# A change to a kernel

A Trainium2 kernel in raw Bass. Each change is traced through the code before it is run; then its result is given, and at the end why.

## The inputs

From the reference program:

~~~python
D_MODEL = 1024
BATCH = 1
SEQ = 256
DEPTH = 2
N_MEM = 256
HEAD_DIM = 64
ROT_DIM = HEAD_DIM // 4
ROPE_THETA = 500000.0
MEM_HEADS = 4
MEM_WIDTH = MEM_HEADS * HEAD_DIM
MIX_WIDTH = D_MODEL
PRIMARY_WIDTH = MIX_WIDTH - MEM_WIDTH
NSA_HEADS = PRIMARY_WIDTH // HEAD_DIM
NSA_KV_GROUPS = 3
NSA_GROUP_SIZE = NSA_HEADS // NSA_KV_GROUPS
NSA_KV_WIDTH = NSA_KV_GROUPS * HEAD_DIM
CMP_BLOCK = 32
CMP_STRIDE = 16
CMP_HIDDEN = 256
SEL_BLOCK = 64
SEL_TOPK = 16
WINDOW = 512
Q_BLOCK = 64
NSA_IN = PRIMARY_WIDTH + 6 * NSA_KV_WIDTH + 3 * NSA_HEADS + MEM_WIDTH
RWKV_HEADS = PRIMARY_WIDTH // HEAD_DIM
DECAY_LORA = 64
AAA_LORA = 64
GATE_LORA = 128
RWKV_SHIFT_W = 3 * PRIMARY_WIDTH + DECAY_LORA + AAA_LORA + GATE_LORA
RWKV_IN = RWKV_SHIFT_W + MEM_WIDTH
RWKV_GN_EPS = HEAD_DIM * 1e-5
FFN_HIDDEN = ((8 * D_MODEL + 3 * 256 - 1) // (3 * 256)) * 256
NORM_EPS = 1e-6
NEG = -1e30
FORCE = 1e6
kernel_name = 'hybrid_nsa_rwkv7_memory_trunk'
~~~

The reference program's inputs, by name, type and shape:

~~~text
x: float32 [1, 256, 1024]
mem: float32 [1, 256, 1024]
positions: int32 [1, 256]
mem_norm_g: float32 [1024]
w_mem_kv: float32 [1024, 512]
pre_mix_g: float32 [2, 1024]
post_mix_g: float32 [2, 1024]
pre_ffn_g: float32 [2, 1024]
post_ffn_g: float32 [2, 1024]
w_out: float32 [2, 1024, 1024]
w_ffn_in: float32 [2, 1024, 5632]
w_ffn_out: float32 [2, 2816, 1024]
nsa_w_in: float32 [1, 1024, 2212]
nsa_gate_b: float32 [1, 36]
nsa_cmp_pos_k: float32 [1, 32, 64]
nsa_cmp_pos_v: float32 [1, 32, 64]
nsa_cmp_k_w1: float32 [1, 2048, 256]
nsa_cmp_k_w2: float32 [1, 256, 64]
nsa_cmp_v_w1: float32 [1, 2048, 256]
nsa_cmp_v_w2: float32 [1, 256, 64]
rwkv_w_in: float32 [1, 1024, 2816]
rwkv_mu: float32 [1, 2560]
rwkv_w0: float32 [1, 768]
rwkv_w2: float32 [1, 64, 768]
rwkv_a0: float32 [1, 768]
rwkv_a2: float32 [1, 64, 768]
rwkv_g2: float32 [1, 128, 768]
rwkv_k_k: float32 [1, 768]
rwkv_k_a: float32 [1, 768]
rwkv_r_k: float32 [1, 12, 64]
rwkv_ln_g: float32 [1, 768]
rwkv_ln_b: float32 [1, 768]
~~~

## The kernel

This version passes the check below. Parts that the changes do not touch are left out, as marked.

~~~python
from contextlib import ExitStack
import numpy as np
import concourse.bass as bass
from concourse import mybir
ALU = mybir.AluOpType
ACT = mybir.ActivationFunctionType
AX = mybir.AxisListType
F32 = mybir.dt.float32
F32R = mybir.dt.float32r
I32 = mybir.dt.int32
P = 128
D = 1024
SEQ = 256
TT = SEQ // P
KD = D // P
HD = 64
MEM_HEADS = 4
MEM_W = MEM_HEADS * HD
PRIM = D - MEM_W
HEADS = PRIM // HD
GROUPS = 3
KVW = GROUPS * HD
ROT = HD // 4
HALF = ROT // 2
ROPE_THETA = 500000.0
CMP_BLOCK = 32
CMP_STRIDE = 16
CMP_HIDDEN = 256
NCMP = (SEQ - CMP_BLOCK) // CMP_STRIDE + 1
CJ = CMP_BLOCK * HD // P
GATES = 3 * HEADS
LORA = 64
GLORA = 128
SHIFT_W = 3 * PRIM + 2 * LORA + GLORA
NSA_IN = PRIM + 6 * KVW + GATES + MEM_W
RWKV_IN = SHIFT_W + MEM_W
FFN = ((8 * D + 3 * 256 - 1) // (3 * 256)) * 256
FC = 256
NFC = FFN // FC
KF = FFN // P
FT = PRIM // P
EPS = 1e-6
GN_EPS = HD * 1e-5
NEG = -1e30
SCALE = float(HD) ** -0.5
KAPPA = float(np.exp(-0.5))
BLK = 16
O_KC, O_VC, O_KS, O_VS, O_KW, O_VW, O_G, O_MQ = (
    PRIM, PRIM + KVW, PRIM + 2 * KVW, PRIM + 3 * KVW, PRIM + 4 * KVW, PRIM + 5 * KVW,
    PRIM + 6 * KVW, PRIM + 6 * KVW + GATES)
A_MEMG, A_PREMIX, A_PREFFN, A_POSK, A_POSV = 0, 8, 24, 40, 56
NA = 72
B_MU, B_W0, B_A0, B_KK, B_KA, B_RK, B_LNG, B_LNB = 0, 20, 26, 32, 38, 44, 50, 56
NB = 62
MAGIC = 12582912.0
TURN = [6.28125, 2029.0 / 2**20, 2 * np.pi - 6.28125 - 2029.0 / 2**20]
RAW, SPL = 5, 3
SLOTS = 3
PIECE = 2048
def weight_pieces(w_mem_kv, nsa_w_in, w1k, w1v, w_out, w_ffn_in, w_ffn_out, rwkv_w_in):
    out, start = [], {}
    def kt_view(w):
        return w.rearrange("(k p) n -> p k n", p=P)
# ... lines 64 to 74 left out
    for layer in range(2):
# ... lines 76 to 90 left out
RWKV_ORDER = [9, 3, 4, 5, 0, 1, 2, 6, 7, 8, 10]
def trunk(nc, x, mem, positions, mem_norm_g, w_mem_kv, pre_mix_g, post_mix_g, pre_ffn_g, post_ffn_g,
# ... lines 93 to 95 left out
    pieces, first = weight_pieces(w_mem_kv, nsa_w_in[0], nsa_cmp_k_w1[0], nsa_cmp_v_w1[0], w_out,
                                  w_ffn_in, w_ffn_out, rwkv_w_in[0])
    NPIECES = len(pieces)
    with ExitStack() as ctx:
        ARENA = (nc.sbuf_base + 127) // 128 * 128
        ROOM = nc.sbuf_usable_end - ARENA
        base = [0]
        def at(offset, name, shape, dt=F32):
            n = 4 * int(np.prod(shape[1:]))
            assert offset + n <= ROOM, (name, offset, n)
            return nc.alloc_sbuf_tensor_at(name, shape, dt, offset=ARENA + offset)
        def put(name, shape, dt=F32):
            n = 4 * int(np.prod(shape[1:]))
            t = at(base[0], name, shape, dt)
            base[0] += (n + 31) // 32 * 32
            return t
        raw = put("w_raw", [P, RAW, PIECE])
        w_hi = put("w_hi", [P, SPL, PIECE], F32R)
        w_lo = put("w_lo", [P, SPL, PIECE], F32R)
        h = put("h", [P, TT, D])
        o_xh = base[0]
        xh = put("x_hi", [P, KD, SEQ], F32R)
        o_xl = base[0]
        xl = put("x_lo", [P, KD, SEQ], F32R)
        o_hn = base[0]
        hn = put("hn", [P, TT, D])
        gain = put("post_gain", [P, D])
        mkv = put("mem_kv", [P, TT, 2 * MEM_W])
        mkT = put("mem_kT", [P, 2, SEQ])
        mqT = put("mem_qT", [P, 2, SEQ])
# ... lines 126 to 142 left out
        PH = base[0]
# ... lines 144 to 155 left out
        KC = at(o, "cmp_inT", [P, 2 * GROUPS, SEQ])
        sc = at(o, "block_scores", [P, TT, HEADS, NCMP])
        o += 6144
        KB = CJ * GROUPS * NCMP
# ... lines 160 to 188 left out
        rtq = at(PH + 4 * TT * NSA_IN + 12288, "rope_tmp_q", [P, 4, TT, HEADS, HALF])
        hh = at(PH, "hidden_hi", [P, KF, SEQ], F32R)
        hl = at(PH + 4 * KF * SEQ, "hidden_lo", [P, KF, SEQ], F32R)
        o = PH + 8 * KF * SEQ
        sg = at(o, "silu", [P, 2, SEQ])
        hid = at(o + 2048, "hidden", [P, 2, SEQ])
        A6 = 4 * FT * SEQ
        C6 = 4 * FT * TT * (P + 1) + 16
        rT, k_T, aT, kkT, gT = (at(PH + A6 * i, n, [P, FT, SEQ]) for i, n in enumerate(
            ("rT", "kT_rwkv", "aT", "kkT", "out_gateT")))
        y_tok = at(PH + 3 * A6, "y_tok", [P, TT, PRIM])
        o = PH + 5 * A6
        o_v = o
# ... lines 202 to 220 left out
        lora = at(o_hn, "lora_w2_a2", [P, PRIM])
        wg = at(o_hn + 6144, "lora_in", [P, 2, SEQ])
        g2 = at(o_hn + 3072, "gate_w2", [P, PRIM])
        gsq = at(o_hn + 4096, "gn_squares", [P, PRIM])
        def pair_buffers(s):
            if s == 0:
                spots = [o_xh, o_xh + 2048, o_xh + 4096, o_xl, o_xl + 2048, o_xl + 4096, o_hn]
            else:
                spots = [o_v + 2048 * i for i in range(6)] + [o_hn + 2048]
            n = f"_{'ab'[s]}"
            half = spots[6]
            return dict(
                DA=at(spots[0], "D_Arb" + n, [P, 2, 2, P]), KR=at(spots[1], "Aak_Ark" + n, [P, 2, 2, P]),
                T=at(spots[2], "Dt_Et" + n, [P, 2, 2, P]), S2=at(spots[3], "pow2" + n, [P, 2, 2, P]),
                S4=at(spots[4], "pow4" + n, [P, 2, 2, P]),
                R=at(spots[5], "R" + n, [P, 2, P]), S8=at(half, "pow8" + n, [P, 2, P]),
                U=[at(half + 1024 + 512 * i, f"U{i}" + n, [P, 2, HD]) for i in range(2)])
        PB = [pair_buffers(s) for s in range(2)]
        sm1 = at(o_hn, "scores_1", [P, SLOTS, 2, SEQ])
        pT1 = at(o_xl, "probsT_1", [P, SLOTS, 4, P])
        SM, PT = [sm, sm1], [pT, pT1]
        psum = ctx.enter_context(nc.psum_tensor("ps", [P, 8, 512], F32))
        def sem(name):
            return ctx.enter_context(nc.semaphore(name))
        landed = [sem(f"w_landed{i}") for i in range(RAW)]
        hi_done = sem("w_hi_done")
        lo_done = sem("w_lo_done")
        used = sem("w_used")
# ... lines 249 to 270 left out
            sem("b_sc"), sem("b_sub"), sem("b_exp"), sem("b_p"), sem("b_tp"), sem("b_pt"))
        a_sc, a_max, a_exp, a_coef, a_p, a_tp, a_ptA, a_ptD, a_pv, a_hi, a_lo = (
            sem("a_sc"), sem("a_max"), sem("a_exp"), sem("a_coef"), sem("a_p"), sem("a_tp"), sem("a_ptA"),
            sem("a_ptD"), sem("a_pv"), sem("a_hi"), sem("a_lo"))
        p_acc, p_sq, p_tmp, p_rms, p_h = (
            sem("p_acc"), sem("p_sq"), sem("p_tmp"), sem("p_rms"), sem("p_h"))
        up_silu, up_mul, up_hi, up_lo = (
            sem("up_silu"), sem("up_mul"), sem("up_hi"), sem("up_lo"))
        in_lora, fm_out, shifted, shb_zero = sem("in_lora"), sem("fm_out"), sem("shifted"), sem("shift_zero")
        l_act, z_mm, a_mm, z_ev, a_ev = sem("lora_act"), sem("z_mm"), sem("a_mm"), sem("z_ev"), sem("a_ev")
        g_mm, g_ev, cs_ok, ex_ok = sem("g_mm"), sem("g_ev"), sem("sums_ok"), sem("exps_ok")
        kk_ok, sq_ok, ss_mm, ss_ev, ss_rt, kn_ok = (
            sem("kk_ok"), sem("sq_ok"), sem("ss_mm"), sem("ss_ev"), sem("ss_rt"), sem("kn_ok"))
        r_ok, rk_ok, bo_mm, bo_ev, bk_ok, ar_ok, tk_mm, tk_ev = (
# ... lines 285 to 294 left out
        def raw_view(i):
            src = pieces[i]
            return raw[:, i % RAW, 0:src.shape[1] * src.shape[2]].rearrange("p (k n) -> p k n", k=src.shape[1])
        def size(i):
            src = pieces[i]
            return src.shape[1] * src.shape[2]
        def kt_of(buf, i, k):
            src = pieces[i]
            n = src.shape[2]
            return buf[:, i % SPL, k * n:(k + 1) * n]
        land_value, count = [], [0] * RAW
        for i in range(NPIECES):
            count[i % RAW] += 16
            land_value.append(count[i % RAW])
        GEMM_ACC = [2, 3, 6, 7]
        NORM_COL = [A_MEMG, A_PREMIX, A_PREFFN, A_PREMIX + 8, A_PREFFN + 8]
        def rows(queue, dst, r, src):
            n = int(np.prod(src.shape)) // P
            v = src if len(src.shape) == 1 else src.rearrange("a b -> (a b)")
            queue.dma_start(dst[r:r + n, :], v.rearrange("(r p) -> r p", p=P)).then_inc(in_vec, 16)
        LOADS_A = [(rowsA, A_MEMG, mem_norm_g), (rowsA, A_PREMIX, pre_mix_g), (rowsA, A_PREFFN, pre_ffn_g),
                   (rowsA, A_POSK, nsa_cmp_pos_k[0]), (rowsA, A_POSV, nsa_cmp_pos_v[0])]
        LOADS_B = [(rowsB, B_MU, rwkv_mu[0]), (rowsB, B_W0, rwkv_w0[0]), (rowsB, B_A0, rwkv_a0[0]),
                   (rowsB, B_KK, rwkv_k_k[0]), (rowsB, B_KA, rwkv_k_a[0]), (rowsB, B_RK, rwkv_r_k[0]),
                   (rowsB, B_LNG, rwkv_ln_g[0]), (rowsB, B_LNB, rwkv_ln_b[0])]
        N_VEC = len(LOADS_A) + len(LOADS_B)
        @block.sync
        def _(sp):
            def load_piece(i):
                if i >= RAW:
                    sp.wait_ge(lo_done, i - RAW + 1)
                sp.dma_start(raw_view(i), pieces[i]).then_inc(landed[i % RAW], 16)
            sp.dma_start(hn[:], mem[0].rearrange("(t p) d -> p t d", p=P)).then_inc(in_mem, 16)
            for item in LOADS_B:
                rows(sp, *item)
# ... lines 330 to 338 left out
        def rows_of(head):
            return slice(HD * (head % 2), HD * (head % 2) + HD)
        nsa_units = [(f, e, t, "nsa") for f in range(FT) for e in range(2) for t in range(TT)]
        mem_units = [(f, e, t, "mem") for f in range(FT, KD) for e in range(2) for t in range(TT)]
        UNITS = [nsa_units + mem_units, mem_units]
        UBASE = [0, len(nsa_units + mem_units)]
        FBASE = [0, KD - FT]
        SC_BANK, PT_BANK = (0, 1, 4), (2, 3, 5)
        LAG_T, LAG_V = 3, 5
        def branches(unit):
            return (2, unit[2] + 1) if unit[3] == "nsa" else (1, TT)
        TURNS = ([("dup", j) for j in range(6)] + [("q", f) for f in range(FT)]
                 + [("dup", j) for j in range(6, 12)] + [("mq", 0), ("mq", 1), ("mk", 0), ("mk", 1)])
        NTURN = len(TURNS) // 2
        PE_STEPS = ["gram", "sq2", "r2", "sq4", "r3", "sq8", "j", "f", "z", "f2", "uj", "f4", "uf", "uf2", "uf4", "y", "s"]
        DVE_STEPS = ["Dt", "D", "Et", "K", "R2", "R3", "J", "Z", "U1", "U2", "U3", "U"]
        ACT_STEPS = ["S2", "S4", "S8", "F", "F2", "F4", "Y", "S"]
        NPAIR = FT // 2
        Y_BANK = (0, 1, 4)
        ROUNDS = TT * NPAIR
        DVE_AFTER = dict(zip(DVE_STEPS, ["gram"] * 4 + ["r2", "r3", "j", "z", "uj", "uf", "uf2", "uf4"]))
        ACT_AFTER = dict(zip(ACT_STEPS, ["sq2", "sq4", "sq8", "f", "f2", "f4", "y", "s"]))
        PE_AFTER = dict(zip(PE_STEPS, PE_STEPS))
        STAGGER = 0
        def in_turn(after):
            todo = [(len(PE_STEPS) * d + PE_STEPS.index(pe_step) + STAGGER * s, s, i, d, name)
                    for d in range(ROUNDS) for s in range(2) for i, (name, pe_step) in enumerate(after.items())
                    if d < NPAIR or pe_step != "s"]
            return [(d, s, name) for _, s, _, d, name in sorted(todo)]
        def normed_heads(d):
            t, c, k = d // NPAIR, 2 * P * (d % NPAIR), 4 * (d % NPAIR)
            return (y_tok[:, t, c:c + 2 * P].rearrange("p (h n) -> p h n", n=HD),
                    gsq[:, c:c + 2 * P].rearrange("p (h n) -> p h n", n=HD), [g[:, k:k + 4] for g in gst])
        def step(steps, d, name):
            last = 1 if steps[-1] in ("s", "S") else 0
            return len(steps) * d - last * max(0, d - NPAIR) + steps.index(name) + 1
        @block.gpsimd
        def _(pool):
            chain = [0]
            def link(ins):
                chain[0] += 1
                ins.then_inc(s_pool, 1)
                pool.wait_ge(s_pool, chain[0])
# ... lines 382 to 403 left out
            pool.affine_select(bc, bc, [[P, TT], [-CMP_STRIDE, NCMP]], ALU.is_ge, NEG,
                               base=1 - CMP_BLOCK, channel_multiplier=1).then_inc(consts, 1)
            link(pool.memset(rowok[:], 1.0))
            pool.affine_select(rowok[:], rowok[:], [[P, TT]], ALU.is_ge, 0.0, base=1 - CMP_BLOCK,
                               channel_multiplier=1).then_inc(consts, 1)
            def load_gain(m):
                if m:
                    pool.wait_ge(p_tmp, TT * m)
                g = (post_mix_g, post_ffn_g)[m % 2]
                pool.dma_start(gain[:], g[m // 2:m // 2 + 1, :].to_broadcast([P, D])).then_inc(in_gain, 16)
# ... lines 414 to 431 left out
            def scale_probs(layer):
                for i, unit in enumerate(UNITS[layer]):
                    u = UBASE[layer] + i
                    nbr, nk = branches(unit)
                    pool.wait_ge(a_coef, u + 1)
                    for b in range(nbr):
                        v = SM[layer][:, u % SLOTS, b, 0:nk * P]
                        ins = pool.tensor_scalar(v, v, coef[:, u % SLOTS, b:b + 1], None, ALU.mult)
                    ins.then_inc(a_p, 1)
# ... lines 441 to 470 left out
            def gn_square(d):
                pool.wait_ge(gn_sub, d + 1)
                y3, q3, _ = normed_heads(d)
                pool.tensor_tensor(q3, y3, y3, ALU.mult).then_inc(gn_sq, 1)
# ... lines 475 to 488 left out
        def _(pe):
            def three(dst, ah, al, bh, bl, start, stop):
                pe.matmul(dst, ah, bh, start=start, stop=False)
                pe.matmul(dst, ah, bl, start=False, stop=False)
                return pe.matmul(dst, al, bh, start=False, stop=stop)
            def norm(n):
                for t in range(TT):
                    pe.wait_ge((n_scA, n_scD)[t], n + 1)
                    for b in range(KD // 2):
                        for j in range(2):
                            k = 2 * b + j
                            ins = pe.transpose(psum[:, b, j * SEQ + t * P:j * SEQ + (t + 1) * P],
                                               hn[:, t, k * P:(k + 1) * P], ident[:])
                        if t:
                            ins.then_inc(n_tp, 1)
            def normed(n, kk):
                if kk % 2 == 0:
                    pe.wait_ge(n_lo, 4 * n + kk // 2 + 1)
            def token_gemm(g, ah, al):
                i0 = first["mem"] if g == 0 else first["nsa"] + 2 * (g - 1)
                n = pieces[i0].shape[2]
                for hf in range(2):
                    pe.wait_ge(lo_done, i0 + hf + 1)
                    for t in range(TT):
# ... lines 513 to 521 left out
                        if hf == 1 and t == 0:
                            ins.then_inc(tok_mm, 1)
                            if g == 0:
                                norm(1)
                    ins.then_inc(used, 1)
            def turn(k):
                if k >= 4:
                    pe.wait_ge((tp0A, tp0D)[k % 2], (k - 4) // 2 + 1)
                for j in range(2):
                    kind, n = TURNS[2 * k + j]
                    for t in range(TT):
                        src = {"dup": lambda: dup[:, t, n, :], "q": lambda: pr[:, t, n * P:(n + 1) * P],
                               "mq": lambda: pr[:, t, O_MQ + n * P:O_MQ + (n + 1) * P],
                               "mk": lambda: mkv[:, t, n * P:(n + 1) * P]}[kind]()
                        ins = pe.transpose(psum[:, k % 4, j * SEQ + t * P:j * SEQ + (t + 1) * P], src, ident[:])
                ins.then_inc(tp0, 1)
            def cmp_gemm():
                for kv in range(2):
                    pe.wait_ge(kp_hi, kv + 1)
                    pe.wait_ge(kp_lo, kv + 1)
                    for hf in range(2):
                        i = first["cmp"] + 2 * kv + hf
                        pe.wait_ge(lo_done, i + 1)
                        for j in range(CJ // 2):
                            jj = CJ // 2 * hf + j
                            ins = three(psum[0:GROUPS * NCMP, 4 + kv, 0:CMP_HIDDEN], kph[kv][:, jj, :], kpl[kv][:, jj, :],
                                        kt_of(w_hi, i, j), kt_of(w_lo, i, j), start=jj == 0, stop=jj == CJ - 1)
                        ins.then_inc(used, 1)
            def scores(layer, i):
                unit = UNITS[layer][i]
# ... lines 552 to 564 left out
            def probs_turn(layer, i):
                unit = UNITS[layer][i]
                u = UBASE[layer] + i
                nbr, nk = branches(unit)
                pe.wait_ge(a_p, u + 1)
                if u >= SLOTS:
                    pe.wait_ge((a_ptA, a_ptD)[(u - SLOTS) % 2], (u - SLOTS) // 2 + 1)
                for b in range(nbr):
                    for k in range(nk):
                        ins = pe.transpose(psum[:, PT_BANK[u % SLOTS], (b * nk + k) * P:(b * nk + k + 1) * P],
                                           SM[layer][:, u % SLOTS, b, k * P:(k + 1) * P], ident[:])
                ins.then_inc(a_tp, 1)
            def values(layer, i):
                unit = UNITS[layer][i]
                u = UBASE[layer] + i
                f, e, t, kind = unit
                nbr, nk = branches(unit)
                head = 2 * f + e
                pe.wait_ge((a_ptA, a_ptD)[u % 2], u // 2 + 1)
                fi = f + FBASE[layer]
                if e == 0 and t == 0 and (f >= 2 or layer):
                    pe.wait_ge(a_lo, fi - 1)
                dst = psum[rows_of(e), 6 + f % 2, t * P:(t + 1) * P]
                todo = []
                for b in range(nbr):
                    for k in range(nk):
                        if kind == "nsa":
                            c = (O_VS, O_VW)[b] + HD * (f // 2)
                            lhs = pr[:, k, c:c + HD]
                        else:
                            c = MEM_W + HD * (head - HEADS)
                            lhs = mkv[:, k, c:c + HD]
                        todo.append((lhs, PT[layer][:, u % SLOTS, b * nk + k, :]))
                if kind == "nsa":
                    todo.append((vcs[:, f // 2, :], pcT[:, t, head, :]))
                for n, (lhs, rhs) in enumerate(todo):
                    ins = pe.matmul(dst, lhs, rhs, start=n == 0, stop=n == len(todo) - 1)
                ins.then_inc(a_pv, 1)
            def attention(layer):
                n = len(UNITS[layer])
                for s in range(n + LAG_V):
                    if s < n:
                        scores(layer, s)
                    if 0 <= s - LAG_T < n:
                        probs_turn(layer, s - LAG_T)
                    if 0 <= s - LAG_V < n:
                        values(layer, s - LAG_V)
            def full_gemm(i0, kt_n, ah, al, ready=None, base=0, n_ready=0):
                for j in range(kt_n // 2):
                    pe.wait_ge(lo_done, i0 + j + 1)
                    if j < n_ready:
                        pe.wait_ge(ready, base + j + 1)
                    for t in range(TT):
                        for nh in range(2):
                            for k in range(2):
                                kk = 2 * j + k
                                c = slice(512 * nh, 512 * nh + 512)
                                ins = three(psum[:, GEMM_ACC[2 * t + nh], :], ah[:, kk, t * P:(t + 1) * P],
                                            al[:, kk, t * P:(t + 1) * P], kt_of(w_hi, i0 + j, k)[:, c],
                                            kt_of(w_lo, i0 + j, k)[:, c], start=kk == 0, stop=kk == kt_n - 1)
                        if t == 0 and j == kt_n // 2 - 1:
                            ins.then_inc(p_acc, 1)
                    ins.then_inc(used, 1)
            def feature_strip(i, bank, norm_step=None):
                pe.wait_ge(lo_done, i + 1)
                for j in range(2):
                    c = slice(P * j, P * j + P)
                    for k in range(KD):
                        if norm_step is not None and j == 0:
                            normed(norm_step, k)
                        ins = three(psum[:, bank, j * SEQ:(j + 1) * SEQ], kt_of(w_hi, i, k)[:, c],
                                    kt_of(w_lo, i, k)[:, c], xh[:, k, :], xl[:, k, :], start=k == 0, stop=k == KD - 1)
                ins.then_inc(used, 1)
            def ffn(layer):
                for c in range(NFC):
                    if c >= 2:
                        pe.wait_ge(up_mul, NFC * layer + c - 1)
                    for part in range(2):
                        feature_strip(first["up", layer] + 2 * c + part, 2 * (c % 2) + part,
                                      2 + 2 * layer if c == 0 and part == 0 else None)
                pe.wait_ge(up_mul, NFC * layer + NFC - 1)
                full_gemm(first["down", layer], KF, hh, hl, up_lo, NFC * layer, NFC)
            pe.wait_ge(consts, 1)
            pe.wait_ge(in_vec, 16 * N_VEC)
            pe.transpose(psum[:, 7, 0:NA], rowsA[:], ident[0:NA, 0:NA])
            pe.transpose(psum[:, 7, P:P + NB], rowsB[:], ident[0:NB, 0:NB]).then_inc(vec_tp, 1)
            norm(0)
            token_gemm(0, mh, ml)
# ... lines 653 to 705 left out
            attention(0)
            pe.wait_ge(a_lo, KD)
            full_gemm(first["out", 0], KD, xh, xl)
            norm(2)
            ffn(0)
            norm(3)
            def strip(q):
                if q >= 2:
                    pe.wait_ge(fm_out, q - 1)
                feature_strip(first["rwkv"] + q, 4 + q % 2, 3 if q == 0 else None)
# ... lines 716 to 719 left out
            pe.wait_ge(shifted, 1)
            pe.wait_ge(a_lo, KD)
            for j in range(FT // 2):
                if j:
# ... lines 724 to 772 left out
            def gemm2(s, bank, pairs):
                for kind, (lhs, rhs) in enumerate(pairs):
                    for e in range(2):
                        ins = pe.matmul(psum[:, bank, (2 * kind + e) * P:(2 * kind + e + 1) * P], lhs(e), rhs(e), start=True, stop=True)
                ins.then_inc(pm[s], 1)
            def applied(s, bank, lhs, rhs):
                for e in range(2):
                    ins = pe.matmul(psum[:, bank, e * HD:(e + 1) * HD], lhs(e), rhs(e), start=True, stop=True)
                ins.then_inc(pm[s], 1)
# ... lines 782 to 785 left out
                def V(s, n, d=d):
                    pe.wait_ge(pv[s], step(DVE_STEPS, d, n))
                def A(s, n, d=d):
                    pe.wait_ge(pa[s], step(ACT_STEPS, d, n))
# ... lines 790 to 892 left out
        def _(act):
            split = [0]
            def split_to(n):
                for i in range(split[0], min(n, NPIECES)):
                    act.wait_ge(landed[i % RAW], land_value[i])
                    if i >= SPL:
                        act.wait_ge(used, i - SPL + 1)
                    act.activation(w_hi[:, i % SPL, 0:size(i)], raw[:, i % RAW, 0:size(i)], ACT.Copy).then_inc(hi_done, 1)
                split[0] = max(split[0], min(n, NPIECES))
            def norm(n):
# ... lines 903 to 916 left out
                for t in range(TT):
                    act.wait_ge((n_sqA, n_sqD)[t], n + 1)
                    act.activation(rms[:, t:t + 1], ssq[:, t:t + 1], ACT.Sqrt, bias=cst[:, 0:1], scale=1.0 / D).then_inc(n_rms, 1)
                    if t == 0:
                        act.wait_ge(n_inv, TT * n + 1)
                        act.activation(hn[:, 0, :], src[:, 0, :], ACT.Copy, scale=rin[:, 0:1]).then_inc(n_scA, 1)
                if n == 0:
                    split_to(1)
# ... lines 925 to 934 left out
            def token_out(g):
                act.wait_ge(tok_mm, g + 1)
                dst = mkv[:, 0, :] if g == 0 else pr[:, 0, 512 * (g - 1):min(512 * g, NSA_IN)]
                act.activation(dst, psum[:, 4 + 2 * (g % 2), 0:dst.shape[1]], ACT.Copy).then_inc(tok_evA, 1)
            def turn_out(k):
                act.wait_ge(tp0, k + 1)
                src = psum[:, k % 4, :].rearrange("p (j n) -> p j n", j=2)
                kind, n = TURNS[2 * k]
                if k < 3:
                    act.activation(KC[0:HD, n:n + 2, :], src[0:HD], ACT.Copy)
                    act.activation(KC[HD:P, n:n + 2, 0:SEQ - 1], src[HD:P, :, 1:SEQ], ACT.Copy).then_inc(tp0A, 1)
                else:
                    dst = {"dup": kT, "q": qT, "mq": mqT, "mk": mkT}[kind]
                    n = n - 6 if kind == "dup" else n
                    act.activation(dst[:, n:n + 2, :], src, ACT.Copy).then_inc(tp0A, 1)
            def attention(layer):
                n = len(UNITS[layer])
                for s in range(n + LAG_V + 1):
# ... lines 953 to 962 left out
                    if 0 <= i < n and (UBASE[layer] + i) % 2 == 0:
# ... lines 964 to 968 left out
                        act.activation(PT[layer][:, u % SLOTS, 0:nbr * nk, :],
                                       psum[:, PT_BANK[u % SLOTS], 0:nbr * nk * P].rearrange("p (k n) -> p k n", n=P),
                                       ACT.Copy).then_inc(a_ptA, 1)
                    i = s - LAG_V
                    if 0 <= i < n and i % 4 == 3:
                        f = UNITS[layer][i][0]
                        act.wait_ge(a_pv, UBASE[layer] + i + 1)
                        act.activation(xh[:, f, :], psum[:, 6 + f % 2, 0:SEQ], ACT.Copy).then_inc(a_hi, 1)
            def post(m, last_piece):
                for t in range(TT):
                    if t == 0:
                        act.wait_ge(p_acc, m + 1)
                    else:
                        act.wait_ge(used, last_piece)
                    act.activation(psum[:, 4 * t:4 * t + 2, :], psum[:, 4 * t + 2:4 * t + 4, :], ACT.Square,
                                   accum_out=ssq[:, 2 + t:3 + t]).then_inc(p_sq, 1)
                    act.wait_ge(p_sq, TT * m + t + 1)
                    act.activation(post_rms[:, t:t + 1], ssq[:, 2 + t:3 + t], ACT.Sqrt, bias=cst[:, 0:1],
                                   scale=1.0 / D).then_inc(p_rms, 1)
            def ffn(layer):
                u0 = NFC * layer
                def hidden_hi(c):
                    act.wait_ge(up_mul, u0 + c + 1)
                    act.activation(hh[:, 2 * c:2 * c + 2, :], hid[:], ACT.Copy).then_inc(up_hi, 1)
                for c in range(NFC):
                    i = first["up", layer] + 2 * c
                    split_to(i + 3)
                    act.wait_ge(used, i + 1)
                    if c:
                        act.wait_ge(up_mul, u0 + c)
                    act.activation(sg[:], psum[:, 2 * (c % 2), :].rearrange("p (j n) -> p j n", j=2), ACT.Silu).then_inc(up_silu, 1)
                    if c:
                        hidden_hi(c - 1)
                    split_to(i + 4)
                hidden_hi(NFC - 1)
                i0 = first["down", layer]
                for j in range(KF // 2):
                    split_to(i0 + j + 3)
            for item in LOADS_A:
                rows(act, *item)
# ... lines 1009 to 1016 left out
            for g in range(1, 6):
# ... lines 1018 to 1021 left out
                if g == 4:
# ... lines 1023 to 1025 left out
                    act.wait_ge(kp_f, 1)
                    act.activation(kph[0][:], kpf[:], ACT.Copy).then_inc(kp_hi, 1)
                    act.wait_ge(kp_f, 2)
                    act.activation(kph[1][:], kpf[:], ACT.Copy).then_inc(kp_hi, 1)
            i = first["cmp"]
            split_to(i + 3)
# ... lines 1032 to 1034 left out
            for kv in range(2):
                act.wait_ge(used, i + 2 * kv + 2)
                if kv == 0:
                    act.wait_ge(kp_lo, 2)
                act.activation(hc[:, kv, :], psum[0:GROUPS * NCMP, 4 + kv, 0:CMP_HIDDEN], ACT.Gelu_apprx_tanh).then_inc(c_gelu, 1)
            turn_out(4)
            act.wait_ge(c_tp, 1)
            act.activation(hcT[:], psum[:, 6, 0:4 * GROUPS * NCMP].rearrange("p (k n) -> p k n", k=4), ACT.Copy).then_inc(c_ht, 1)
            for k in range(6, NTURN, 2):
                turn_out(k)
            act.wait_ge(c_kt, 1)
            act.activation(kcT[:], psum[:, 7, 256:256 + GROUPS * NCMP], ACT.Copy).then_inc(c_ktv, 1)
            split_to(i + 7)
            for t in range(TT):
# ... lines 1049 to 1051 left out
            for t in range(TT):
                for q in range(3):
                    act.wait_ge(b_tp, 3 * t + q + 1)
                    act.activation(pcT[:, t, 4 * q:4 * q + 4, :],
                                   psum[0:NCMP, 3 * t + q, :].rearrange("p (h n) -> p h n", h=4), ACT.Copy).then_inc(b_pt, 1)
            attention(0)
            i = first["out", 0]
# ... lines 1059 to 1065 left out
            def strip_out(q):
                act.wait_ge(used, first["rwkv"] + q + 1)
                src = psum[:, 4 + q % 2, :].rearrange("p (j n) -> p j n", j=2)
                if q == 10:
                    act.activation(mqT[:], src, ACT.Copy).then_inc(fm_out, 1)
                    return
                if q == 0:
                    act.wait_ge(shb_zero, 3)
                if q >= 2:
                    act.wait_ge(shifted, q - 1)
                act.activation(shb[q % 2][:, :, 1:SEQ + 1], src, ACT.Copy).then_inc(fm_out, 1)
            def col(base, f):
                return colB[:, base + f:base + f + 1]
            for q in range(11):
# ... lines 1080 to 1097 left out
                if q == 2:
                    for j in range(FT // 2):
                        act.wait_ge(g_mm, j + 1)
                        act.activation(gT[:, 2 * j:2 * j + 2, :], psum[:, j, :].rearrange("p (j n) -> p j n", j=2), ACT.Copy).then_inc(g_ev, 1)
                if q == 3:
                    act.wait_ge(cs_ok, 1)
# ... lines 1104 to 1120 left out
            COPIES = {"S2": (2, "S2"), "S4": (0, "S4"), "S8": (2, "S8"), "F": (0, "S2"), "F2": (1, "S4"), "F4": (2, "S8")}
            def gn_root(d):
                act.wait_ge(gn_var, d + 1)
                var = normed_heads(d)[2][1]
                act.activation(var, var, ACT.Sqrt, bias=cst[:, 1:2], scale=1.0 / HD).then_inc(gn_rt, 1)
# ... lines 1126 to 1163 left out
        def _(dve):
            chain = [0]
            def link(ins):
                chain[0] += 1
                ins.then_inc(s_dve, 1)
                dve.wait_ge(s_dve, chain[0])
            split = [0]
            def split_to(n):
                for i in range(split[0], min(n, NPIECES)):
                    dve.wait_ge(hi_done, i + 1)
                    dve.tensor_tensor(w_lo[:, i % SPL, 0:size(i)], raw[:, i % RAW, 0:size(i)], w_hi[:, i % SPL, 0:size(i)],
                                      ALU.subtract).then_inc(lo_done, 1)
                split[0] = max(split[0], min(n, NPIECES))
# ... lines 1177 to 1190 left out
            def norm(n):
                src = hn if n == 0 else h
                if n < 2:
                    norm_start(n)
                for t in range(TT):
                    dve.wait_ge(n_rms, TT * n + t + 1)
                    dve.reciprocal(rin[:, t:t + 1], rms[:, t:t + 1]).then_inc(n_inv, 1)
                    if t == 0 and n >= 2:
                        norm_start(n)
                dve.wait_ge(n_inv, TT * (n + 1))
                dve.tensor_scalar(hn[:, 1, :], src[:, 1, :], rin[:, 1:2], None, ALU.mult).then_inc(n_scD, 1)
            def norm_lo(n):
                dl, dh = (ml, mh) if n == 0 else (xl, xh)
                for b in range(KD // 2):
                    dve.wait_ge(n_hi, 4 * n + b + 1)
                    for j in range(2):
                        k = 2 * b + j
                        c = NORM_COL[n] + k
                        ins = dve.scalar_tensor_tensor(dl[:, k, :], psum[:, b, j * SEQ:(j + 1) * SEQ], colA[:, c:c + 1],
                                                       dh[:, k, :], ALU.mult, ALU.subtract)
                    ins.then_inc(n_lo, 1)
            def token_out(g):
                i0 = first["mem"] if g == 0 else first["nsa"] + 2 * (g - 1)
                dve.wait_ge(used, i0 + 2)
                dst = mkv[:, 1, :] if g == 0 else pr[:, 1, 512 * (g - 1):min(512 * g, NSA_IN)]
                dve.tensor_copy(dst, psum[:, 5 + 2 * (g % 2), 0:dst.shape[1]]).then_inc(tok_evD, 1)
            def turn_out(k):
                dve.wait_ge(tp0, k + 1)
                src = psum[:, k % 4, :].rearrange("p (j n) -> p j n", j=2)
                kind, n = TURNS[2 * k]
                if k < 3:
                    dve.tensor_copy(KC[0:HD, n:n + 2, :], src[0:HD])
                    dve.tensor_copy(KC[HD:P, n:n + 2, 0:SEQ - 1], src[HD:P, :, 1:SEQ]).then_inc(tp0D, 1)
                else:
                    dst = {"dup": kT, "q": qT, "mq": mqT, "mk": mkT}[kind]
                    n = n - 6 if kind == "dup" else n
                    dve.tensor_copy(dst[:, n:n + 2, :], src).then_inc(tp0D, 1)
            def rope(a, b, cos, sin, tmp, done=None):
                dve.tensor_tensor(tmp[0], a, cos, ALU.mult)
                dve.tensor_tensor(tmp[1], b, sin, ALU.mult)
                dve.tensor_tensor(tmp[2], a, sin, ALU.mult)
                link(dve.tensor_tensor(tmp[3], b, cos, ALU.mult))
                dve.tensor_tensor(a, tmp[0], tmp[1], ALU.subtract)
                ins = dve.tensor_tensor(b, tmp[2], tmp[3], ALU.add)
                if done is None:
                    link(ins)
                else:
                    ins.then_inc(done, 1)
            def rope_heads(col, heads, tmp, done):
                v = pr[:, :, col:col + heads * HD].rearrange("p t (h d) -> p t h d", d=HD)
                tr = trig[:, 0:TT]
                cos, sin = (tr[:, :, i, :].unsqueeze(2).to_broadcast([P, TT, heads, HALF]) for i in (1, 0))
                rope(v[:, :, :, 0:HALF], v[:, :, :, HALF:ROT], cos, sin, tmp, done)
            def attention(layer):
                n = len(UNITS[layer])
                for s in range(n + LAG_V + 1):
                    if s < n:
# ... lines 1248 to 1260 left out
                        link(ins)
                        dve.tensor_scalar(nbias[:, u % SLOTS, 0:nbr], mx[:, u % SLOTS, 0:nbr], -SCALE, None, ALU.mult).then_inc(a_max, 1)
                    i = s - 1
                    if 0 <= i < n:
# ... lines 1265 to 1284 left out
                    if 0 <= i < n and i % 4 == 3:
                        f = UNITS[layer][i][0]
                        dve.wait_ge(a_hi, f + FBASE[layer] + 1)
                        dve.tensor_tensor(xl[:, f, :], psum[:, 6 + f % 2, 0:SEQ], xh[:, f, :], ALU.subtract).then_inc(a_lo, 1)
            def post(m):
                dve.wait_ge(in_gain, 16 * (m + 1))
                for t in range(TT):
                    dve.wait_ge(p_sq, TT * m + t + 1)
                    dve.tensor_tensor(hn[:, t, :].rearrange("p (b n) -> p b n", b=2), psum[:, 4 * t + 2:4 * t + 4, :],
                                      gain[:].rearrange("p (b n) -> p b n", b=2), ALU.mult).then_inc(p_tmp, 1)
                    dve.wait_ge(p_rms, TT * m + t + 1)
                    dve.wait_ge(p_tmp, TT * m + t + 1)
                    link(dve.reciprocal(post_rin[:, t:t + 1], post_rms[:, t:t + 1]))
                    dve.scalar_tensor_tensor(h[:, t, :], hn[:, t, :], post_rin[:, t:t + 1], h[:, t, :],
                                             ALU.mult, ALU.add).then_inc(p_h, 1)
            def ffn(layer):
                u0 = NFC * layer
                def hidden_lo(c):
                    dve.wait_ge(up_hi, u0 + c + 1)
                    dve.tensor_tensor(hl[:, 2 * c:2 * c + 2, :], hid[:], hh[:, 2 * c:2 * c + 2, :],
                                      ALU.subtract).then_inc(up_lo, 1)
                for c in range(NFC):
                    i = first["up", layer] + 2 * c
                    split_to(i + 3)
                    if c:
                        hidden_lo(c - 1)
                        dve.wait_ge(up_lo, u0 + c)
                    split_to(i + 4)
                    dve.wait_ge(up_silu, u0 + c + 1)
                    dve.wait_ge(used, i + 2)
                    dve.tensor_tensor(hid[:], sg[:], psum[:, 2 * (c % 2) + 1, :].rearrange("p (j n) -> p j n", j=2),
                                      ALU.mult).then_inc(up_mul, 1)
                hidden_lo(NFC - 1)
                i0 = first["down", layer]
                for j in range(KF // 2):
                    split_to(i0 + j + 3)
            norm(0)
            dve.wait_ge(vec_tp, 1)
# ... lines 1323 to 1347 left out
            PI = float(np.nextafter(np.float32(np.pi), np.float32(0)))
# ... lines 1349 to 1379 left out
            dve.tensor_tensor(gates[:], pr[:, :, O_G:O_G + GATES], gateb[:].unsqueeze(1).to_broadcast([P, TT, GATES]),
                              ALU.add).then_inc(gl_s, 1)
            dve.wait_ge(trig_s, 1)
            small = [rt[:, 48 * k:48 * k + 48].rearrange("p (t h d) -> p t h d", t=TT, d=HALF) for k in range(4)]
# ... lines 1384 to 1433 left out
            def col(base, f):
                return colB[:, base + f:base + f + 1]
            def shift(q):
                dve.wait_ge(fm_out, q + 1)
                f0 = 2 * RWKV_ORDER[q]
                dst = wg if q == 0 else (rT, k_T, vT)[f0 // FT]
                j0 = 0 if q == 0 else f0 % FT
                link(dve.tensor_tensor(dst[:, j0:j0 + 2, :], shb[q % 2][:, :, 0:SEQ], shb[q % 2][:, :, 1:SEQ + 1], ALU.subtract))
                for i in range(2):
                    ins = dve.scalar_tensor_tensor(dst[:, j0 + i, :], dst[:, j0 + i, :], col(B_MU, f0 + i),
                                                   shb[q % 2][:, i, 1:SEQ + 1], ALU.mult, ALU.add)
                ins.then_inc(shifted, 1)
# ... lines 1446 to 1510 left out
            def mask(i, n=1):
                return dmask[:, i:i + n, :].rearrange("p k n -> p (k n)").unsqueeze(1).to_broadcast([P, 2, n * P])
            def gn_mean(d):
                for s in range(2):
                    dve.wait_ge(pa[s], step(ACT_STEPS, d, "Y"))
                y3, _, st3 = normed_heads(d)
                if d >= NPAIR:
                    dve.wait_ge(gn_ok, d - NPAIR + 1)
                link(dve.tensor_reduce(st3[0], y3, AX.X, ALU.add))
                link(dve.tensor_scalar(st3[0], st3[0], 1.0 / HD, None, ALU.mult))
                dve.tensor_tensor(y3, y3, st3[0].unsqueeze(2).to_broadcast([P, 4, HD]), ALU.subtract).then_inc(gn_sub, 1)
            def gn_variance(d):
                dve.wait_ge(gn_sq, d + 1)
                _, q3, st3 = normed_heads(d)
                dve.tensor_reduce(st3[1], q3, AX.X, ALU.add).then_inc(gn_var, 1)
            def gn_scale(d):
                y3, _, st3 = normed_heads(d)
                dve.wait_ge(gn_rt, d + 1)
                link(dve.reciprocal(st3[2], st3[1]))
                dve.tensor_tensor(y3, y3, st3[2].unsqueeze(2).to_broadcast([P, 4, HD]), ALU.mult).then_inc(gn_ok, 1)
            for d, s, name in in_turn(DVE_AFTER):
                t = d // NPAIR
                b, B0 = PB[s], 4 * s
                def M(n):
                    dve.wait_ge(pm[s], step(PE_STEPS, d, n))
                def own(n):
                    dve.wait_ge(pv[s], step(DVE_STEPS, d, n))
                def uu(bank):
                    return psum[:, B0 + bank, 0:2 * HD].rearrange("p (e n) -> p e n", e=2)
                R = b["R"][:].rearrange("p e n -> p (e n)")
# ... lines 1541 to 1595 left out
_NAMES = ["x", "mem", "positions", "mem_norm_g", "w_mem_kv", "pre_mix_g", "post_mix_g", "pre_ffn_g", "post_ffn_g",
# ... lines 1597 to 1599 left out
def kernel(**inputs):
# ... lines 1601 to 1604 left out
    for name in _NAMES:
        a = np.ascontiguousarray(inputs[name])
        arrays[name] = a
        args.append(nc.dram_tensor(name, a.shape, mybir.dt.from_np(a.dtype), kind="ExternalInput").ap())
    out = nc.dram_tensor("out", (1, SEQ, D), F32, kind="ExternalOutput").ap()
# ... lines 1610 to 1613 left out
~~~

## The check

Each version is built for the chip and then run in the instruction-level simulator with its race detector on. The run must end, and the outputs must be finite and agree with the reference within bounds. A version can fail by a data race, a semaphore race, a deadlock, NaN or inf, wrong values, a read of memory that it has not written, or a refusal by the build. The simulator fills memory that was never written with NaN and refuses most reads of bytes that still belong to an earlier tile. The race detector takes semaphore waits and drains, with what follows from them, as order. Queue order serves between TensorE's matmuls and transposes, except in the row-tile case below; on another engine it does not order a compute instruction's write after an earlier compute instruction's read, whatever the distance. It also counts as data races, when nothing orders them, two engines on one PSUM bank and 32-partition quadrant, reads included; two matmuls from different row tiles of one tiling mode into one bank and quadrant; and two Pool instructions in which different Q7 cores both read or both write the same 16 partitions, the cores being counted from each operand's start partition. A wait on an engine's compute instruction covers its earlier compute instructions. Most reads of SBUF or PSUM bytes last written under another tensor's name are refused, padding included.

## Change 1, to the kernel above

~~~diff
--- before.py
+++ after.py
@@ -113,10 +113,9 @@
         w_hi = put("w_hi", [P, SPL, PIECE], F32R)
         w_lo = put("w_lo", [P, SPL, PIECE], F32R)
         h = put("h", [P, TT, D])
-        o_xh = base[0]
-        xh = put("x_hi", [P, KD, SEQ], F32R)
-        o_xl = base[0]
-        xl = put("x_lo", [P, KD, SEQ], F32R)
+        o_x = base[0]
+        xx = put("x_hi_lo", [P, KD, 2, SEQ], F32R)
+        xh, xl = xx[:, :, 0, :], xx[:, :, 1, :]
         o_hn = base[0]
         hn = put("hn", [P, TT, D])
         gain = put("post_gain", [P, D])
@@ -192,6 +191,7 @@
         o = PH + 8 * KF * SEQ
         sg = at(o, "silu", [P, 2, SEQ])
         hid = at(o + 2048, "hidden", [P, 2, SEQ])
+        side = at(o + 4096, "lo_products", [P, 2, 2, SEQ])
         A6 = 4 * FT * SEQ
         C6 = 4 * FT * TT * (P + 1) + 16
         rT, k_T, aT, kkT, gT = (at(PH + A6 * i, n, [P, FT, SEQ]) for i, n in enumerate(
@@ -224,7 +224,7 @@
         gsq = at(o_hn + 4096, "gn_squares", [P, PRIM])
         def pair_buffers(s):
             if s == 0:
-                spots = [o_xh, o_xh + 2048, o_xh + 4096, o_xl, o_xl + 2048, o_xl + 4096, o_hn]
+                spots = [o_x + 2048 * i for i in range(6)] + [o_hn]
             else:
                 spots = [o_v + 2048 * i for i in range(6)] + [o_hn + 2048]
             n = f"_{'ab'[s]}"
@@ -237,7 +237,7 @@
                 U=[at(half + 1024 + 512 * i, f"U{i}" + n, [P, 2, HD]) for i in range(2)])
         PB = [pair_buffers(s) for s in range(2)]
         sm1 = at(o_hn, "scores_1", [P, SLOTS, 2, SEQ])
-        pT1 = at(o_xl, "probsT_1", [P, SLOTS, 4, P])
+        pT1 = at(o_x, "probsT_1", [P, SLOTS, 4, P])
         SM, PT = [sm, sm1], [pT, pT1]
         psum = ctx.enter_context(nc.psum_tensor("ps", [P, 8, 512], F32))
         def sem(name):
@@ -274,8 +274,8 @@
             sem("a_ptD"), sem("a_pv"), sem("a_hi"), sem("a_lo"))
         p_acc, p_sq, p_tmp, p_rms, p_h = (
             sem("p_acc"), sem("p_sq"), sem("p_tmp"), sem("p_rms"), sem("p_h"))
-        up_silu, up_mul, up_hi, up_lo = (
-            sem("up_silu"), sem("up_mul"), sem("up_hi"), sem("up_lo"))
+        up_silu, up_mul, up_hi, up_lo, up_side, up_gate = (
+            sem("up_silu"), sem("up_mul"), sem("up_hi"), sem("up_lo"), sem("up_side"), sem("up_gate"))
         in_lora, fm_out, shifted, shb_zero = sem("in_lora"), sem("fm_out"), sem("shifted"), sem("shift_zero")
         l_act, z_mm, a_mm, z_ev, a_ev = sem("lora_act"), sem("z_mm"), sem("a_mm"), sem("z_ev"), sem("a_ev")
         g_mm, g_ev, cs_ok, ex_ok = sem("g_mm"), sem("g_ev"), sem("sums_ok"), sem("exps_ok")
@@ -307,6 +307,7 @@
             count[i % RAW] += 16
             land_value.append(count[i % RAW])
         GEMM_ACC = [2, 3, 6, 7]
+        DOWN_ACC = [4, 5, 6, 7]
         NORM_COL = [A_MEMG, A_PREMIX, A_PREFFN, A_PREMIX + 8, A_PREFFN + 8]
         def rows(queue, dst, r, src):
             n = int(np.prod(src.shape)) // P
@@ -609,7 +610,7 @@
                         probs_turn(layer, s - LAG_T)
                     if 0 <= s - LAG_V < n:
                         values(layer, s - LAG_V)
-            def full_gemm(i0, kt_n, ah, al, ready=None, base=0, n_ready=0):
+            def full_gemm(i0, kt_n, ah, al, ready=None, base=0, n_ready=0, acc=GEMM_ACC):
                 for j in range(kt_n // 2):
                     pe.wait_ge(lo_done, i0 + j + 1)
                     if j < n_ready:
@@ -619,7 +620,7 @@
                             for k in range(2):
                                 kk = 2 * j + k
                                 c = slice(512 * nh, 512 * nh + 512)
-                                ins = three(psum[:, GEMM_ACC[2 * t + nh], :], ah[:, kk, t * P:(t + 1) * P],
+                                ins = three(psum[:, acc[2 * t + nh], :], ah[:, kk, t * P:(t + 1) * P],
                                             al[:, kk, t * P:(t + 1) * P], kt_of(w_hi, i0 + j, k)[:, c],
                                             kt_of(w_lo, i0 + j, k)[:, c], start=kk == 0, stop=kk == kt_n - 1)
                         if t == 0 and j == kt_n // 2 - 1:
@@ -635,15 +636,27 @@
                         ins = three(psum[:, bank, j * SEQ:(j + 1) * SEQ], kt_of(w_hi, i, k)[:, c],
                                     kt_of(w_lo, i, k)[:, c], xh[:, k, :], xl[:, k, :], start=k == 0, stop=k == KD - 1)
                 ins.then_inc(used, 1)
+            def wide_strip(i, bank, norm_step=None):
+                pe.wait_ge(lo_done, i + 1)
+                for j in range(2):
+                    c = slice(P * j, P * j + P)
+                    for k in range(KD):
+                        if norm_step is not None and j == 0:
+                            normed(norm_step, k)
+                        pe.matmul(psum[:, bank + j, :], kt_of(w_hi, i, k)[:, c], xx[:, k, :, :].rearrange("p c n -> p (c n)"),
+                                  start=k == 0, stop=False)
+                        ins = pe.matmul(psum[:, bank + j, 0:SEQ], kt_of(w_lo, i, k)[:, c], xh[:, k, :],
+                                        start=False, stop=k == KD - 1)
+                ins.then_inc(used, 1)
             def ffn(layer):
                 for c in range(NFC):
                     if c >= 2:
                         pe.wait_ge(up_mul, NFC * layer + c - 1)
                     for part in range(2):
-                        feature_strip(first["up", layer] + 2 * c + part, 2 * (c % 2) + part,
-                                      2 + 2 * layer if c == 0 and part == 0 else None)
+                        wide_strip(first["up", layer] + 2 * c + part, 4 * (c % 2) + 2 * part,
+                                   2 + 2 * layer if c == 0 and part == 0 else None)
                 pe.wait_ge(up_mul, NFC * layer + NFC - 1)
-                full_gemm(first["down", layer], KF, hh, hl, up_lo, NFC * layer, NFC)
+                full_gemm(first["down", layer], KF, hh, hl, up_lo, NFC * layer, NFC, DOWN_ACC)
             pe.wait_ge(consts, 1)
             pe.wait_ge(in_vec, 16 * N_VEC)
             pe.transpose(psum[:, 7, 0:NA], rowsA[:], ident[0:NA, 0:NA])
@@ -980,7 +993,8 @@
                         act.wait_ge(p_acc, m + 1)
                     else:
                         act.wait_ge(used, last_piece)
-                    act.activation(psum[:, 4 * t:4 * t + 2, :], psum[:, 4 * t + 2:4 * t + 4, :], ACT.Square,
+                    a0, s0 = (4 + 2 * t, 2 * t) if m % 2 else (4 * t + 2, 4 * t)
+                    act.activation(psum[:, s0:s0 + 2, :], psum[:, a0:a0 + 2, :], ACT.Square,
                                    accum_out=ssq[:, 2 + t:3 + t]).then_inc(p_sq, 1)
                     act.wait_ge(p_sq, TT * m + t + 1)
                     act.activation(post_rms[:, t:t + 1], ssq[:, 2 + t:3 + t], ACT.Sqrt, bias=cst[:, 0:1],
@@ -993,13 +1007,18 @@
                 for c in range(NFC):
                     i = first["up", layer] + 2 * c
                     split_to(i + 3)
-                    act.wait_ge(used, i + 1)
                     if c:
                         act.wait_ge(up_mul, u0 + c)
-                    act.activation(sg[:], psum[:, 2 * (c % 2), :].rearrange("p (j n) -> p j n", j=2), ACT.Silu).then_inc(up_silu, 1)
-                    if c:
-                        hidden_hi(c - 1)
-                    split_to(i + 4)
+                    for part in range(2):
+                        act.wait_ge(used, i + 1 + part)
+                        bank = 4 * (c % 2) + 2 * part
+                        act.activation(side[:, part], psum[:, bank:bank + 2, SEQ:2 * SEQ], ACT.Copy).then_inc(up_side, 1)
+                        if part == 0:
+                            act.wait_ge(up_gate, u0 + c + 1)
+                            act.activation(sg[:], sg[:], ACT.Silu).then_inc(up_silu, 1)
+                            if c:
+                                hidden_hi(c - 1)
+                            split_to(i + 4)
                 hidden_hi(NFC - 1)
                 i0 = first["down", layer]
                 for j in range(KF // 2):
@@ -1290,7 +1309,8 @@
                 dve.wait_ge(in_gain, 16 * (m + 1))
                 for t in range(TT):
                     dve.wait_ge(p_sq, TT * m + t + 1)
-                    dve.tensor_tensor(hn[:, t, :].rearrange("p (b n) -> p b n", b=2), psum[:, 4 * t + 2:4 * t + 4, :],
+                    a0 = 4 + 2 * t if m % 2 else 4 * t + 2
+                    dve.tensor_tensor(hn[:, t, :].rearrange("p (b n) -> p b n", b=2), psum[:, a0:a0 + 2, :],
                                       gain[:].rearrange("p (b n) -> p b n", b=2), ALU.mult).then_inc(p_tmp, 1)
                     dve.wait_ge(p_rms, TT * m + t + 1)
                     dve.wait_ge(p_tmp, TT * m + t + 1)
@@ -1306,14 +1326,17 @@
                 for c in range(NFC):
                     i = first["up", layer] + 2 * c
                     split_to(i + 3)
+                    bank = 4 * (c % 2)
+                    dve.wait_ge(up_side, 2 * (u0 + c) + 1)
+                    dve.tensor_tensor(sg[:], psum[:, bank:bank + 2, 0:SEQ], side[:, 0], ALU.add).then_inc(up_gate, 1)
                     if c:
                         hidden_lo(c - 1)
                         dve.wait_ge(up_lo, u0 + c)
                     split_to(i + 4)
+                    dve.wait_ge(up_side, 2 * (u0 + c) + 2)
+                    link(dve.tensor_tensor(hid[:], psum[:, bank + 2:bank + 4, 0:SEQ], side[:, 1], ALU.add))
                     dve.wait_ge(up_silu, u0 + c + 1)
-                    dve.wait_ge(used, i + 2)
-                    dve.tensor_tensor(hid[:], sg[:], psum[:, 2 * (c % 2) + 1, :].rearrange("p (j n) -> p j n", j=2),
-                                      ALU.mult).then_inc(up_mul, 1)
+                    dve.tensor_tensor(hid[:], sg[:], hid[:], ALU.mult).then_inc(up_mul, 1)
                 hidden_lo(NFC - 1)
                 i0 = first["down", layer]
                 for j in range(KF // 2):
~~~

### Trace

1. The diff, hunk by hunk.
 - Allocation: `x_hi` and `x_lo` become one `x_hi_lo` [P, 8, 2, 256], 16384 bytes; `xh`, `xl` are views.
 - `side` [P,2,2,SEQ], 4096 bytes at PH+45056+4096 = PH+49152.
 - `pair_buffers(0)`: six 2048-byte spots from `o_x`. `pT1`: moves to `o_x`.
 - New semaphores `up_side`, `up_gate`; `DOWN_ACC` = banks 4..7; `full_gemm` takes `acc`.
 - PE: `wide_strip` fills two banks per part; chunk c uses banks 4(c%2)..+3.
 - ACT `post`: odd m reads 4+2t, writes squares to 2t. ACT `ffn`: two copies into `side`, Silu in place on `sg`.
 - DVE `post`: same `a0`. DVE `ffn`: adds into `sg` and `hid`, then the product; the wait on `used` goes.

2. Layout of the views. Row k of `xx` holds 1024 bytes of hi, then 1024 of lo. `xx[:, k, :, :].rearrange("p c n -> p (c n)")` is contiguous with 512 elements: columns 0..255 hi, 256..511 lo. Both halves are written under the one name. The operand is 512 wide, and the output is exactly one 2 KiB bank.

3. Arithmetic of `wide_strip`. At k=0 the wide matmul has start=True, clears the bank's bits and sets all 512 columns. The narrow one adds w_lo·xh to columns 0..255. After k=7 the low half holds w_hi·xh + w_lo·xh and the high half w_hi·xl. Their sum is what `three` gave. Feature group j goes to bank+j, and `psum[:, bank:bank+2, ...]` maps it to `sg[:, j, :]`. Does the high half lack a stop? Its last matmul has stop=False. The Trainium skill's PSUM page says the last flag has no observable effect and that a synchronised read of a partial sum is allowed; how the builder treats the flag is not shown.

4. PSUM at the start of `ffn`. `norm(2)` transposes into banks 0..3. Part 0, j=0 writes bank 0 after `normed(2, 0)`, n_lo ≥ 9, so bank 0 has been read by DVE, and by ACT through n_hi. By k=6 the wait is n_lo ≥ 12, so banks 1..3 are free before j=1 and part 1. Chunk 1 writes 4..7 without an `up_mul` wait. `post(0)` used them before (squares in 4,5; reads of 6,7). DVE's reads precede its n_lo in its queue, and its p_sq wait orders the squares. Ordered.

5. Chunk reuse. FFN = 2816, NFC = 11, KF = 22. At c=2 PE waits up_mul ≥ u0+1, that is chunk 0's product. A wait on that instruction covers DVE's two PSUM adds, and DVE had waited on up_side for both ACT copies. At c=10 (banks 0..3) the wait is u0+9, chunk 8. The down GEMM waits u0+10, chunk 9, the last user of 4..7, while chunk 10 is emptied from 0..3. No bank is shared there.

6. ACT against DVE inside a chunk. ACT copies banks 0,1 (upper halves) and increments up_side; DVE reads banks 0,1 only after 2(u0+c)+1. ACT then reads 2,3: other banks. DVE reads 2,3 after 2(u0+c)+2. At c+1 ACT first waits up_mul ≥ u0+c+1. The removed `used` wait is replaced: ACT waits used ≥ i+1+part before each copy.

7. `sg`. DVE writes it at c while its own product at c-1 read it; queue order alone would not serve. ACT's `act.wait_ge(up_mul, u0 + c)` precedes the side copy, and DVE waits on up_side, so the chain orders it. Silu waits up_gate ≥ u0+c+1, and the product waits up_silu ≥ u0+c+1. For c=0 of layer 1, ACT's `hidden_hi(10)` waited up_mul 11 earlier.

8. `side`. `side[:, 0]` at c overwrites what DVE read at c-1; the up_mul wait covers that add. The same wait covers `side[:, 1]`. First read follows first write.

9. `hid`. The add at c follows `dve.wait_ge(up_lo, u0 + c)`, hence `hidden_lo(c-1)` and, through up_hi, ACT's read. The add is in `link`, so the in-place product reads complete data. Each add has one PSUM input and one SBUF input; legal.

10. Can the waits form a cycle? Chunk c, i its first piece. ACT: split_to(i+3) needs used ≥ i for piece i+2, given by PE's previous strip, which needs lo_done ≥ i, already split at c-1. Then up_mul u0+c from DVE at c-1, which needs only ACT's c-1 copies and Silu. Then used i+1, side, up_gate from DVE, Silu, `hidden_hi(c-1)`, split_to(i+4) needing used i+1. DVE: up_side, add, up_hi, up_lo, split, second side, up_silu. Strip i+1 needs lo_done i+2, within split_to(i+3). Nothing in DVE before up_gate needs ACT's Silu of the same chunk. It runs for c=0, 5, 10 alike.

11. `post`, odd m. t=0 accumulators are DOWN_ACC[0:2] = 4,5, and a0=4; t=1 are 6,7, and a0=6. Scratch at t=0 is 0,1 while PE still writes 6,7; at t=1 scratch is 2,3 while DVE may read 4,5. Chunk 10's reads of 0..3 were finished before ACT's `hidden_hi(10)`. Even m keeps 2,3 and 6,7.

12. After `post(1)`. `norm(3)` transposes into 0..3 after n_scA, an ACT instruction later than both squares. Strips into 4,5 wait `normed(3, 0)`, after DVE's reads of 4..7. Ordered.

13. Overlays. `pair_buffers(0)` takes `o_x`+0..12288, rows 0..5; rows 6 and 7 (12288..16384), which hold memory attention output, stay whole. Its R needs 1024 bytes at +10240. `pT1` is 3·4·128·4 = 6144 bytes, rows 0..2; attention(1) writes rows 6 and 7 only. It now overlaps D_Arb, Aak_Ark and Dt_Et instead of S2, S4 and R. The printed schedule makes those DVE writes follow "gram", and the PE order puts gram on one side of attention. Where attention(1) stands, and who fills rows 0..5 with the gated outputs, is left out, so an ordering there cannot be settled.

14. `side` placement. PH+49152..53248 lies past the former `hid` end. Layer-1 buffers whose places are left out, shift buffers among them, may lie there; whether one is filled before `ffn(0)` ends is not printed. The space total cannot be formed, though `at` asserts it.

15. Weighing. No printed line yields a fault. The riskiest new access is DVE's write to `sg` over its own earlier read, closed by `act.wait_ge(up_mul, u0 + c)`. What remains are the unseen overlays of `side` and `pT1`. The forecast is a pass.

Verdict before the run: it passes the check (chance of passing: 77 in 100).

### Result

The version passed the check. It also gave the right result on a Trainium2 chip.

## Why change 1 passed

A near version failed with a data race:

~~~text
PsumBankConflict: PSUM bank conflict (core 0): Activation READ(ps) and the earlier PE WRITE(ps) both use PSUM bank 2, partitions 0-31, and nothing orders them: the earlier instruction is PE instruction #1597 and engine Activation is only synchronized with PE instructions through #1595.
Prior Instruction I-2460 :  PE Matmult out=[dt.float32@ps_set+1024:[[4096, 128], [1, 512]]] in=[dt.float32r@w_lo_51_set:[[6144, 128], [1, 512]], dt.float32r@hidden_hi_115_set:[[5632, 128], [1, 128]]] start_tensor_calc=False stop_tensor_calc=False tile_size=(128, 128) tile_position=(0, 0) 
[cut]
~~~

From that version to this one:

~~~diff
--- before.py
+++ after.py
@@ -308,4 +308,5 @@
             land_value.append(count[i % RAW])
         GEMM_ACC = [2, 3, 6, 7]
+        DOWN_ACC = [4, 5, 6, 7]
         NORM_COL = [A_MEMG, A_PREMIX, A_PREFFN, A_PREMIX + 8, A_PREFFN + 8]
         def rows(queue, dst, r, src):
@@ -610,5 +611,5 @@
                     if 0 <= s - LAG_V < n:
                         values(layer, s - LAG_V)
-            def full_gemm(i0, kt_n, ah, al, ready=None, base=0, n_ready=0):
+            def full_gemm(i0, kt_n, ah, al, ready=None, base=0, n_ready=0, acc=GEMM_ACC):
                 for j in range(kt_n // 2):
                     pe.wait_ge(lo_done, i0 + j + 1)
@@ -620,5 +621,5 @@
                                 kk = 2 * j + k
                                 c = slice(512 * nh, 512 * nh + 512)
-                                ins = three(psum[:, GEMM_ACC[2 * t + nh], :], ah[:, kk, t * P:(t + 1) * P],
+                                ins = three(psum[:, acc[2 * t + nh], :], ah[:, kk, t * P:(t + 1) * P],
                                             al[:, kk, t * P:(t + 1) * P], kt_of(w_hi, i0 + j, k)[:, c],
                                             kt_of(w_lo, i0 + j, k)[:, c], start=kk == 0, stop=kk == kt_n - 1)
@@ -656,5 +657,5 @@
                                    2 + 2 * layer if c == 0 and part == 0 else None)
                 pe.wait_ge(up_mul, NFC * layer + NFC - 1)
-                full_gemm(first["down", layer], KF, hh, hl, up_lo, NFC * layer, NFC)
+                full_gemm(first["down", layer], KF, hh, hl, up_lo, NFC * layer, NFC, DOWN_ACC)
             pe.wait_ge(consts, 1)
             pe.wait_ge(in_vec, 16 * N_VEC)
@@ -993,5 +994,6 @@
                     else:
                         act.wait_ge(used, last_piece)
-                    act.activation(psum[:, 4 * t:4 * t + 2, :], psum[:, 4 * t + 2:4 * t + 4, :], ACT.Square,
+                    a0, s0 = (4 + 2 * t, 2 * t) if m % 2 else (4 * t + 2, 4 * t)
+                    act.activation(psum[:, s0:s0 + 2, :], psum[:, a0:a0 + 2, :], ACT.Square,
                                    accum_out=ssq[:, 2 + t:3 + t]).then_inc(p_sq, 1)
                     act.wait_ge(p_sq, TT * m + t + 1)
@@ -1308,5 +1310,6 @@
                 for t in range(TT):
                     dve.wait_ge(p_sq, TT * m + t + 1)
-                    dve.tensor_tensor(hn[:, t, :].rearrange("p (b n) -> p b n", b=2), psum[:, 4 * t + 2:4 * t + 4, :],
+                    a0 = 4 + 2 * t if m % 2 else 4 * t + 2
+                    dve.tensor_tensor(hn[:, t, :].rearrange("p (b n) -> p b n", b=2), psum[:, a0:a0 + 2, :],
                                       gain[:].rearrange("p (b n) -> p b n", b=2), ALU.mult).then_inc(p_tmp, 1)
                     dve.wait_ge(p_rms, TT * m + t + 1)
~~~

The place most easily broken is the hand-over from the last up chunk to the down GEMM. `wide_strip(..., 4 * (c % 2) + 2 * part, ...)` puts chunk 10 in banks 0..3. PE then waits only `up_mul, NFC * layer + NFC - 1`, which is 10 in layer 0: chunk 9's product. Chunk 10 may still be being read. `DOWN_ACC = [4, 5, 6, 7]`, passed to `full_gemm`, keeps the new writes off those banks, and the wait has freed 4..7, chunk 9's banks.

The near version accumulated in `GEMM_ACC`, 2, 3, 6, 7. Its message names a PE write of bank 2 with `w_lo` and `hidden_hi` (a down-GEMM matmul, the second of `three`) and an Activation read synchronised only through #1595. That read is likely the part-1 copy of banks 2 and 3 into `side`, held only by `used`. The unchanged kernel was safe with `GEMM_ACC` because `2 * (c % 2) + part` kept chunk 10 in banks 0 and 1.

The deciding rule is in the message and the Trainium skill's PSUM page: two engines on one bank and quadrant need an order. Both `a0` choices in `post` follow the accumulators to 4..7 for odd m.

The trace in hindsight. The forecast was right. Step 5 decided it, with correct numbers: wait u0+10, chunk 10 in 0..3, down GEMM in 4..7. Step 11 rightly carried this into `post`. Step 15 ranked the `sg` overwrite above it, though the near run broke at the banks.

Step 9, "The add at c follows `dve.wait_ge(up_lo, u0 + c)`", fails at c=0, where `if c:` skips it. In layer 1 PE's `up_lo` waits, then `p_acc` and `p_sq`, order it.

Step 10, "needs only ACT's c-1 copies and Silu": DVE's trip c-1 also waits `up_hi` for `hidden_hi(c-2)`. ACT issues that in its own trip c-1, so no cycle arises.

Steps 13 and 14 left overlays open on left-out lines; the simulator pass and the correct chip result settle them for these runs.

To carry over. When a change widens the PSUM banks of a double-buffered stage, recount which banks its last trip still holds when the next stage starts, against the exact wait value before that stage, and move the next stage's accumulators and all their readers together.
